# A change to a kernel

A Trainium2 kernel in raw Bass. Each change is traced through the code before it is run; then its result is given, and at the end why.

## The inputs

From the reference program:

~~~python
D_MODEL = 1024
BATCH = 1
SEQ = 256
DEPTH = 2
GRID_W = 64
CTX_LEN = 256
N_MIXERS = 2
N_A = (DEPTH + 1) // 2
N_B = DEPTH // 2
MLA_HEADS = 8
QK_NOPE = 128
QK_ROPE = 64
V_DIM = 128
QK_DIM = QK_NOPE + QK_ROPE
Q_LORA = 384
KV_LORA = 256
ROPE_THETA = 10000.0
Q_BLOCK = 128
GM_CHUNK = 128
GM_GROUPS = 8
GM_HALF = 2 * D_MODEL
GM_GROUP_DIM = GM_HALF // GM_GROUPS
FFN_HIDDEN = 4 * D_MODEL
N_MOD = 6
EPS = 1e-6
REL_BUCKETS = 32
REL_MAX_EXACT = 16
REL_MAX_DIST = 128
ATTN_HEADS = 8
GLA_HEADS = 4
GLA_DK = 64
GLA_DV = 128
GLA_RANK = 16
GLA_TAU = 16.0
GLA_CHUNK = 64
SWA_HEADS = ATTN_HEADS
SWA_KV_HEADS = 2
SWA_DH = 64
SWA_WINDOW = 128
MOBA_HEADS = ATTN_HEADS
MOBA_KV_HEADS = 2
MOBA_DH = 128
MOBA_BLOCK = 256
MOBA_TOPK = 3
MOBA_Q_CHUNK = 32
A_WIDTH = GLA_HEADS * GLA_DV
B_WIDTH = SWA_HEADS * SWA_DH
C_WIDTH = MOBA_HEADS * MOBA_DH
EVEN_WIDTH = A_WIDTH + B_WIDTH
EVEN_COLS = 2832
ODD_SPLITS = (C_WIDTH, MOBA_KV_HEADS * MOBA_DH, MOBA_KV_HEADS * MOBA_DH, C_WIDTH)
def setup_inputs(seed=0):
    out = dict(first_inputs(seed))
    for name, value in second_inputs(seed + 1).items():
        if name != "x":
            out[name + "_2"] = value
    return out
def setup_inputs(seed=0):
    import zlib
    import numpy as np
    out = dict(_drawn_inputs(seed))
    spreads = {}
    factors = {'ctx': 2.887,
     'norm_mix_g': 2.79,
     'mla_q_a_norm': 8.0,
     'mla_kv_a_norm': 8.0,
     'mla_q_norm': 8.0,
     'mla_k_norm': 8.0,
     'gm_ln_g': 4.91,
     'gm_ln_b': 8.0,
     'gm_bs': 4.926,
     'norm_gain_2': 3.822,
     'final_gain_2': 2.902,
     'rel_bias_2': 3.108,
     'gla_b_up_2': 3.451,
     'gla_norm_gain_2': 8.0,
     'swa_sinks_2': 8.0}
    for name, (base, spread) in spreads.items():
        noise = np.random.default_rng([zlib.crc32(name.encode()), seed]).standard_normal(out[name].shape)
        drawn = base * np.exp(spread * noise) if base else spread * noise
        out[name] = __import__('jax').numpy.asarray(drawn.astype(out[name].dtype))
    for name, factor in factors.items():
        out[name] = (out[name] * factor).astype(out[name].dtype)
    return out
~~~

## The kernel

This version passes the check below. Parts that the changes do not touch are left out, as marked.

~~~python
import numpy as np
from contextlib import ExitStack
import concourse.bass as bass
from concourse import mybir
P = 128
D = 1024
KT = D // P
S = 256
CTX = 256
SC = S + CTX
H = 8
Q_LORA, KV_LORA, ROPE = 384, 256, 64
# ... lines 13 to 20 left out
NEG = -1e30
# ... lines 22 to 37 left out
        self.chunk0, self.group0 = {}, {}
        self.after_chunk, self.after_group = [], []
# ... lines 40 to 57 left out
TOKEN_BANKS = {'even_av': (3, 7), 'odd_v': (3, 7)}
OUT_BANKS = ('even_out', 'odd_out')
def banks_of_groups(count):
    banks = []
# ... lines 62 to 93 left out
def build_program(nc, vecs, consts, gm_rows, c_rows, rel_ext, x_in, ctx_in, ada, weights,
                  gm_ws, gla_w_up, out):
    fp32, fp32r = mybir.dt.float32, mybir.dt.float32r
    ALU, ACT, AX = mybir.AluOpType, mybir.ActivationFunctionType, mybir.AxisListType
    ds = bass.ds
    count, split0 = Count(), split_base()
    chunk0, group0 = count.chunk0, count.group0
    after_chunk, after_group = count.after_chunk, count.after_group
# ... lines 102 to 106 left out
    with hold:
        def sb(name, shape, dt=fp32, stack=hold):
            return stack.enter_context(nc.sbuf_tensor(name, shape, dt))
        def sem(name):
            return hold.enter_context(nc.semaphore(name))
# ... lines 112 to 119 left out
        const = sb("const", [P, P + 18])
# ... lines 121 to 125 left out
        act_hi = sb("act_hi", [P, KT, S + 2], fp32r)
        act_lo = sb("act_lo", [P, KT, S + 2], fp32r)
        scaled = sb("scaled", [P, 2, S + 2])
        rstd_tok = sb("rstd_tok", [P, 4])
        tile_f32 = sb("tile_f32", [P, 4, S])
        sq = sb("sq", [P, KT, S])
        std = sb("std", [P, SC])
        rstd = sb("rstd", [P, SC])
        square_sum = sb("square_sum", [P, S])
        eps = sb("eps", [P, 1])
        ones = sb("ones", [P, P])
        mean = sb("mean", [P, P])
        small = sb("small", [P, 96])
        with ExitStack() as mla:
            with ExitStack() as first:
                in_f32 = sb("mla_in", [P, 2, SC], fp32, first)
                in_hi = sb("mla_in_hi", [P, 2, SC], fp32r, first)
# ... lines 143 to 149 stand in the diff
                sq_ctx = sb("sq_ctx", [P, KT, CTX], fp32, first)
# ... lines 151 to 165 stand in the diff
        bias = sb("bias", [P, 16, S], fp32, late)
        anti = sb("anti", [P, P], fp32, late)
        with ExitStack() as ffn:
            hid_hi = sb("hid_hi", [P, FFN // P, S], fp32r, ffn)
            hid_lo = sb("hid_lo", [P, FFN // P, S], fp32r, ffn)
# ... lines 171 to 226 left out
        bank = [hold.enter_context(nc.psum_tensor(f"bank{i}", [P, 512], fp32)) for i in range(8)]
        def width_of(c):
            return 6 * P if c < chunk0["kv_b_k"] else CW
        def V(name, a=0, n=None):
            lo, hi = vec_at[name]
            return vec[:, lo + a:hi if n is None else lo + a + n]
        ws_sum = sq[:, 0:4, :].rearrange("p a (b c) -> p (a b) c", c=P)
        bs_all = sq[:, 4:8, :].rearrange("p a (b c) -> p (a b) c", c=P)
        cq_hi, cq_lo = om_hi[:, 0:3, :], om_lo[:, 0:3, :]
        ckv_hi, ckv_lo = (t[:, 3:7, :].rearrange("p (k c) s -> p k (c s)", c=2) for t in (om_hi, om_lo))
        def squares_before(norm):
            return 8 * norm
# ... lines 239 to 245 stand in the diff
        def spread_bank(h):
            return 2 + h if h < 2 else h % 2
        def one_column(j):
            return const[:, P + 7 - j:P + 15 - j]
        small_in, x_in_sem, ctx_in_sem, rope_in = sem("small_in"), sem("x_loaded"), sem("ctx_loaded"), sem("rope_in")
        rows_in, const_in = sem("rows_in"), sem("const_in")
        first_in = [sem(f"first_in{i}") for i in range(2 * RING)]
        table_in, gm_in, masks_in = sem("table_in"), sem("gm_in"), sem("masks_in")
        raw_in = [sem(f"raw_in{i}") for i in range(RING)]
        ada_in = [sem(f"ada_in{i}") for i in range(RING)]
        weight_hi, weight_lo, matmul_steps = sem("weight_hi"), sem("weight_lo"), sem("matmul_steps")
        evacuated = sem("evacuated")
        split_src, split_hi, split_lo = sem("split_src"), sem("split_hi"), sem("split_lo")
        hid_squared = sem("hid_squared")
        silu_ready, silu_row_ready, ada_used, ada_added = (
            sem(n) for n in ("silu_ready", "silu_row_ready", "ada_used", "ada_added"))
        scale_done, gained, shift_used = sem("first_scale"), sem("first_gain"), sem("first_shift")
        ctx_squared, rstd_ready, x_normed = sem("ctx_squared"), sem("first_rstd"), sem("x_normed")
        in_src, in_hi_done, in_lo_done = sem("in_src"), sem("in_hi"), sem("in_lo")
        ckv_squared = sem("ckv_squared")
        setup = sem("setup")
        squared, square_sums, sums_ready, std_ready = (
            sem(n) for n in ("squared", "square_sums", "sums_ready", "std_ready"))
        dve_own, act_own = sem("dve_own"), sem("act_own")
        raw_hi, raw_lo, shift_hi, shift_lo, gains = (
            sem(n) for n in ("raw_hi", "raw_lo", "shift_hi", "shift_lo", "gains"))
        relu_ready, gated, std_tok, tok_scale = (
            sem(n) for n in ("relu_ready", "gated", "std_tok", "tok_scale"))
        cq_high, q_eps = sem("cq_high"), sem("q_eps")
# ... lines 275 to 283 stand in the diff
                 self.turned_read, self.values) = (
                    sem(f"{name}_{n}") for n in ("scores", "logits", "negmax", "probs", "normed",
                                                 "turned", "turned_read", "values"))
        latent, window, blocks = Attention("latent"), Attention("window"), Attention("blocks")
        table_sums, table_out, table_stored, table_skewed, bias_turned, bias_ready = (
            sem(n) for n in ("table_sums", "table_out", "table_stored", "table_skewed",
                             "bias_turned", "bias_ready"))
        ln_counted, ln_var, ln_std, v_normed, ws_sums, ws_sum_ready, mixed = (
            sem(n) for n in ("ln_counted", "ln_var", "ln_std", "v_normed", "ws_sums", "ws_sum_ready", "mixed"))
        g_z, g_z_ready, g_ln, g_cum, g_last, g_exp, g_factors, g_turned, g_tok = (
            sem("gla_" + n) for n in ("z", "z_ready", "ln", "cum", "last", "exp", "factors",
                                      "k_turned", "k_tok"))
        g_kv, g_state, g_att, g_att_ready, g_o, g_squared, g_sums, g_std, g_rstd, g_spread = (
            sem("gla_" + n) for n in ("kv", "state", "att", "att_ready", "o", "o_squared",
                                      "o_sums", "o_std", "o_rstd", "o_spread"))
        v_turned, v_tok, att_zero = sem("v_turned"), sem("v_tok"), sem("att_zero")
        out_ready, out_written = sem("out_ready"), sem("out_written")
# ... lines 301 to 305 left out
        def _(sp):
# ... lines 307 to 331 left out
            sp.dma_start(silu_row[:], c_rows[0].partition_broadcast(P)).then_inc(rows_in, 16)
            sp.dma_start(silu_ctx[:], c_rows[1].partition_broadcast(P)).then_inc(rows_in, 16)
            sp.dma_start(x[:], x_in).then_inc(x_in_sem, 16)
            sp.dma_start(ctx[:], ctx_in).then_inc(ctx_in_sem, 16)
# ... lines 336 to 344 left out
                load_weights(k - 2)
            load_shift(KT - 1)
            load_weights(KT - 2)
            load_weights(KT - 1)
            sp.dma_start(const[:], consts["const"]).then_inc(const_in, 16)
# ... lines 350 to 356 stand in the diff
                if 12 + a < 26:
                    load_weights(12 + a)
                load_ada(a)
            sp.wait_ge(latent.values, H)
            sp.dma_start(onehot[:], consts["onehot"]).then_inc(table_in, 16)
            sp.dma_start(rel[:], rel_ext).then_inc(table_in, 16)
            sp.dma_start(anti[:], consts["anti"]).then_inc(table_in, 16)
# ... lines 364 to 369 left out
            sp.wait_ge(table_out, 1)
            sp.dma_start(scratch.rearrange("(t h) d -> h t d", t=2), table[:]).then_inc(table_stored, 16)
            sp.wait_ge(table_stored, 16)
            skewed = bass.AP(scratch.tensor, 0, [[1, P], [MASKW, 16], [1, S]])
            sp.dma_start(bias[:], skewed).then_inc(table_skewed, 16)
# ... lines 375 to 398 left out
        def _(pe):
            def split_product(dst, w, a, start, stop, weights_move=False):
                if weights_move:
                    w, a = a, w
                pe.matmul(dst, w[0], a[0], start=start, stop=False)
                pe.matmul(dst, w[0], a[1], start=False, stop=False)
                return pe.matmul(dst, w[1], a[0], start=False, stop=stop)
            def weight(c, col, width):
                slot = c % RING
                return w_hi[:, slot, col:col + width], w_lo[:, slot, col:col + width]
            def project(name, k_tiles, a, width=S, tiles=KT, locals_=None, it=None, per=0, a_wait=None,
                        a_sem=split_lo, banks=2):
                c0, n0 = chunk0[name], group0[name]
                for i in (range(len(dict(STAGES)[name])) if locals_ is None else locals_):
                    pe.wait_ge(weight_lo, at(c0 + i + 1, it, 8))
                    for t in range(tiles):
                        g, k = divmod(i * tiles + t, k_tiles)
                        n = n0 + g
                        if k == 0 and (banks != 3 or g >= 3):
                            pe.wait_ge(evacuated, at(n + 1 - banks, it, per))
                        if g == 0 and a_wait is not None:
                            pe.wait_ge(a_sem, a_wait(k))
                        dst = bank[n % 2] if banks == 2 else bank[g % 3] if banks == 3 else bank[(g + 2) % 4]
                        last = split_product(dst[:, 0:width], weight(c0 + i, t * P, P), a(k),
                                             k == 0, k == k_tiles - 1)
                        if k == k_tiles - 1 or t == tiles - 1:
                            last.then_inc(matmul_steps, 1)
                    yield i
# ... lines 427 to 439 left out
            def run(stage):
                for _ in stage:
                    pass
# ... lines 443 to 468 left out
                return {"a_wait": lambda k: RAW[name] + k + 1, "a_sem": raw_lo, "banks": 4}
# ... lines 470 to 493 left out
            def first_projections(k):
                pe.wait_ge(weight_lo, k + 1)
                pe.wait_ge(in_lo_done, k + 1)
                for g in range(6):
                    tok = slice(CTX, SC) if g < 3 else slice(0, SC)
# ... lines 499 to 513 left out
            def low_rank_sums():
                for qt in range(2):
                    for k in range(3):
                        last = pe.matmul(bank[7][:, qt:qt + 1], sq[:, k, qt * P:(qt + 1) * P], ones[:, 0:1],
                                         start=k == 0, stop=k == 2)
                last.then_inc(lora_sums, 1)
            def latent_sums():
                pe.wait_ge(ckv_squared, 2)
                for k in range(2):
                    last = pe.matmul(bank[5][:], ones[:], sq_lora[:, k, :], start=k == 0, stop=k == 1)
                last.then_inc(lora_sums, 1)
# ... lines 525 to 570 stand in the diff
                for tt in range(4):
                    tok = slice(tt * P, (tt + 1) * P)
                    pe.wait_ge(evacuated, n0 + tt - 1)
                    for k in range(2):
                        last = split_product(bank[(n0 + tt) % 2][:], weight(c, k * 512, 512),
                                             (ckv_hi[:, k, tok], ckv_lo[:, k, tok]), k == 0, k == 1,
                                             weights_move=True)
# ... lines 578 to 595 stand in the diff
                    pe.wait_ge(latent.turned_read, u - 1)
                for kt in range(4):
                    last = pe.transpose(bank[6 + u % 2][:, kt * P:(kt + 1) * P],
                                        p_mla[:, u % 2, kt * P:(kt + 1) * P], ident)
                last.then_inc(latent.turned, 1)
            def latent_values(h):
                pe.wait_ge(latent.turned_read, 2 * h + 2)
                if h >= 2:
                    pe.wait_ge(split_src, split0["mla_o"] + h - 1)
                for kt in range(4):
# ... lines 606 to 621 stand in the diff
            run(project("mla_out", 8, lambda k: (om_hi[:, k, :], om_lo[:, k, :]),
                        a_wait=lambda k: split0["mla_o"] + k + 1))
            def rel_table():
                pe.wait_ge(table_in, 48)
# ... lines 626 to 628 left out
            def turn_biases(part):
                if part == 0:
                    pe.wait_ge(table_skewed, 16)
                for i in (2 * part, 2 * part + 1):
                    pe.matmul(bank[5 + i % 2][:], anti[:], bias[:, 2 * i:2 * i + 2, :],
                              start=True, stop=True).then_inc(bias_turned, 1)
            def ffn(up, down_, split, norm, then_turn):
                hidden = split0[split + "_hid"]
                stage = project(up, 8, act_and_shift, width=S + 2, locals_=range(8), per=8, **raw(split + "_in"))
# ... lines 638 to 657 left out
            stage = project("gm_u0", 8, act_and_shift, width=S + 2, **raw("gm_in"))
# ... lines 659 to 664 left out
            with pe.Fori(0, 2) as it:
                for b in range(2):
                    n = group0["gm_v"] + 2 * b
                    project_tokens("gm_v", range(4 * b, 4 * b + 4), (3 - 2 * b - 1, 3 - 2 * b), normed, 2, 512,
                                   it=it, groups=(at(n - 2, it, 4), at(n - 2, it, 4)),
                                   a_wait=(lambda k: split0["gm_in"] + k + 1) if b == 0 else None)
# ... lines 671 to 689 left out
            def scores(att_, heads, u):
                h, qt = divmod(u, 2)
                q, k_, _ = heads(h)
# ... lines 693 to 755 left out
                wait = {"a_wait": lambda k: RAW[stage_in] + k + 1, "a_sem": raw_lo}
# ... lines 757 to 891 left out
        def _(act):
            def convert(c, it=None, per=0):
                if c >= n_chunks:
                    return
                slot = c % RING
                act.wait_ge(raw_in[slot], at(16 * (1 + c // RING), it, 32))
                if c >= RING:
                    act.wait_ge(matmul_steps, at(after_chunk[c - RING], it, per))
                act.activation(w_hi[:, slot, 0:width_of(c)], raw[:, slot, 0:width_of(c)], ACT.Copy).then_inc(weight_hi, 1)
# ... lines 901 to 903 left out
            def evacuate(name, g, dst, func=ACT.Copy, scale=1.0, width=S, it=None, groups=0, steps=0,
                         bank_=None, square=None):
                n = group0[name] + g
                src = bank[n % 2 if bank_ is None else bank_][:, 0:width]
                act.wait_ge(matmul_steps, at(after_group[n], it, steps))
                if square is not None:
                    act.activation(square, src, ACT.Square)
                act.activation(dst, src, func, scale=scale).then_inc(evacuated, 1)
# ... lines 912 to 933 left out
            def beat(a, logits_, probs, turned, sinks, b):
# ... lines 935 to 942 left out
                if b < H:
                    for u in (2 * b, 2 * b + 1):
# ... lines 945 to 948 left out
                        last = act.activation(probs[:, u % 2, 0:w], logits_[:, u % 2, 0:w], ACT.Exp,
                                              bias=small[:, u:u + 1], accum_out=small[:, 16 + u:17 + u])
                        if sinks:
                            s = (u // 2 % 2) * 4 + u // 4
                            last = act.activation(small[:, 32 + u:33 + u], V("sinks", s, 1), ACT.Exp,
                                                  bias=small[:, u:u + 1])
# ... lines 955 to 968 left out
            for k in range(KT):
# ... lines 970 to 974 left out
                act.activation(in_f32[:, k % 2, CTX:SC], sq[:, k, :], ACT.Identity, scale=mod_in[:, KT + k, 0:1],
                               bias=mod_in[:, k, 0:1])
                act.wait_ge(x_normed, 2 * k + 2)
                act.activation(in_f32[:, k % 2, 0:CTX], ctx[:, k, :], ACT.Identity, scale=mod_in[:, KT + k, 1:2],
                               bias=mod_in[:, k, 1:2]).then_inc(in_src, 1)
# ... lines 980 to 982 left out
                act.activation(in_hi[:, k % 2, :], in_f32[:, k % 2, :], ACT.Copy).then_inc(in_hi_done, 1)
# ... lines 984 to 986 left out
            for g in range(3):
                act.wait_ge(matmul_steps, after_group[g])
                act.activation(sq[:, g, :], bank[g][:, 0:S], ACT.Square)
                act.activation(cq_hi[:, g, :], bank[g][:, 0:S], ACT.Copy, scale=V("q_a_norm", g, 1)).then_inc(cq_high, 1)
            act.wait_ge(evacuated, 3)
            evacuate("mla_in", 3, ckv[:, 0, :], width=SC, bank_=3)
            evacuate("mla_in", 4, ckv[:, 1, :], width=SC, bank_=4)
            evacuate("mla_in", 5, kpe[:], scale=V("k_g_rope"), width=SC, square=sq_lora[:, 2, :], bank_=5)
            convert(11)
            for i in range(6):
                for g in (2 * i, 2 * i + 1):
                    if g >= 8:
# ... lines 999 to 1021 stand in the diff
                                      scale=1.0 / QK, bias=eps_q[:, qt:qt + 1])
            last.then_inc(q_std, 1)
            root(std[0:H, :], bank[4][0:H, :], QK, k_sums, H, k_std)
# ... lines 1025 to 1037 stand in the diff
                    hv, qv = divmod(v, 2)
                    act.wait_ge(latent.turned, v + 1)
                    if hv >= 2:
                        act.wait_ge(latent.values, hv - 1)
                    act.activation(pt_mla[:, hv % 2, :, qv * P:(qv + 1) * P],
                                   bank[6 + v % 2][:].rearrange("p (k q) -> p k q", k=4),
                                   ACT.Copy).then_inc(latent.turned_read, 1)
                if u % 2 == 1 and h >= 2:
                    split(split0["mla_o"] + h - 2, om_hi[:, h - 2, :])
            for h in (H - 2, H - 1):
                split(split0["mla_o"] + h, om_hi[:, h, :])
            def output_projection(name, g_):
                for g in range(KT):
                    if g == KT - 1:
                        raw_tile(name, g, g_)
# ... lines 1053 to 1059 left out
            def bias_part(part):
                for i in (2 * part, 2 * part + 1):
                    act.wait_ge(bias_turned, i + 1)
                    act.activation(bias[:, 2 * i:2 * i + 2, :],
                                   bank[5 + i % 2][:].rearrange("p (a b) -> p a b", a=2),
                                   ACT.Copy).then_inc(bias_ready, 1)
# ... lines 1066 to 1069 left out
            def ffn(stage, norm_number, shift, g_, after_norm):
# ... lines 1071 to 1073 left out
                with act.Fori(0, 4) as it:
                    for g in range(8):
# ... lines 1076 to 1081 left out
                        act.activation(relu[:, g % 2, :], scaled[:, g % 2, 0:S], ACT.Relu,
                                       bias=scaled[:, g % 2, S:S + 1]).then_inc(relu_ready, 1)
# ... lines 1084 to 1109 left out
            for g in range(8):
                act.wait_ge(evacuated, group0["gm_u0"] + g + 1)
                act.activation(u_gm[:, g, :], scaled[:, g % 2, 0:S], ACT.Gelu,
                               bias=scaled[:, g % 2, S:S + 1]).then_inc(gated, 1)
                convert(chunk0["gm_u0"] + g + 4)
                split(split0["gm_in"] + g, s_hi[:, g, :])
            with act.Fori(0, 2) as it:
                for b in range(2):
                    for j in range(4):
                        if j == 3:
                            for tt in range(2):
                                evacuate("gm_v", 2 * b + tt, v_gm[:, tt, ds(it * 1024 + b * 512, 512)], ACT.Gelu,
                                         width=512, it=it, steps=10, bank_=2 * ((b + 1) % 2) + tt)
# ... lines 1123 to 1238 left out
        def _(dve):
            own = [0]
            def then(ins):
                own[0] += 1
                ins.then_inc(dve_own, 1)
                dve.wait_ge(dve_own, own[0])
            def convert(c, it=None):
                if c >= n_chunks:
                    return
                slot = c % RING
                dve.wait_ge(weight_hi, at(c + 1, it, 8))
                w = width_of(c)
                dve.tensor_tensor(w_lo[:, slot, 0:w], raw[:, slot, 0:w], w_hi[:, slot, 0:w].bitcast(fp32),
                                  ALU.subtract).then_inc(weight_lo, 1)
            def modulate(a):
                m, o = divmod(a, KT)
                dve.wait_ge(ada_in[a % RING], 16 * (a // RING + 1))
                dve.tensor_tensor_reduce(ada_raw[:, a % RING, :], ada_raw[:, a % RING, :], silu_row[:], 1.0,
                                         V("ada_b0", 2 * KT + a, 1), ALU.mult, ALU.add,
                                         mods[:, m, o:o + 1]).then_inc(ada_used, 1)
# ... lines 1259 to 1275 left out
            def normed_tile(i, src, g, rs, shift=None):
# ... lines 1277 to 1279 left out
                ins = dve.scalar_tensor_tensor(dst, src, g, rs, ALU.mult, ALU.mult)
# ... lines 1281 to 1292 left out
            def evacuate(name, g, dst, rows=P, width=S, it=None, groups=0):
                n = group0[name] + g
                dve.wait_ge(matmul_steps, at(after_group[n], it, groups))
                dve.tensor_tensor(dst, bank[bank_of[n] if name[0] in "eo" else (g + 2) % 4][0:rows, 0:width],
                                  rstd[0:rows, 0:width], ALU.mult).then_inc(evacuated, 1)
# ... lines 1298 to 1340 left out
            for number, tok in ((1, slice(CTX, SC)), (2, slice(0, CTX))):
                dve.wait_ge(std_ready, number)
                dve.reciprocal(rstd[:, tok], std[:, tok]).then_inc(rstd_ready, 1)
# ... lines 1344 to 1347 left out
            modulate(0)
            convert(8)
            convert(9)
            convert(10)
            for g in range(3):
                dve.wait_ge(cq_high, g + 1)
                dve.scalar_tensor_tensor(cq_lo[:, g, :], bank[g][:, 0:S], V("q_a_norm", g, 1),
                                         cq_hi[:, g, :].bitcast(fp32), ALU.mult, ALU.subtract).then_inc(evacuated, 1)
# ... lines 1356 to 1422 stand in the diff
                if sinks:
                    total = small[:, 64 + u:65 + u]
# ... lines 1425 to 1448 stand in the diff
                    dve.wait_ge(split_lo, i - 3)
                    dve.tensor_copy(tile_f32[:, i % 4, :], bank[2 + h % 2][:, 0:S]).then_inc(split_src, 1)
            modulation(0)
            modulation(1)
            modulation(2)
            gain_of(2, mods[:, SCALE1, :], V("norm_ffn_g", 0, KT))
# ... lines 1455 to 1464 left out
            dve.memset(rstd[:, S:S + 2], 1.0).then_inc(relu_ready, 2)
# ... lines 1466 to 1528 left out
            for t in range(GM // P):
                ins = dve.scalar_tensor_tensor((bs_all if t % 2 else mix_bias)[:, t // 2, :], ws_sum[:, t // 2, :],
# ... lines 1531 to 1766 left out
def constants():
    const = np.zeros((P, P + 18), np.float32)
# ... lines 1769 to 1773 left out
    tok = np.arange(S)
    row, col = (tok // 64).astype(np.float32), (tok % 64).astype(np.float32)
# ... lines 1776 to 1782 left out
    rope = np.zeros((P, P + 2 * S), np.float32)
    for r in range(2):
        f = slice(r * ROPE, (r + 1) * ROPE)
        rope[f, f] = rotation.T
# ... lines 1787 to 1802 left out
def tiles(w, n_out=None):
# ... lines 1804 to 1815 left out
def kernel(**inputs):
# ... lines 1817 to 1823 left out
    both = lambda v: np.concatenate([v, v])
    q_g, k_g = a["mla_q_norm"][0], a["mla_k_norm"][0]
    vecs = {
        "c": cols(a["c"][0]), "c_ctx": cols(a["c_ctx"]), "ada_b0": cols(a["ada_b"][0]),
        "ada_b1": cols(a["ada_b"][1].reshape(6, D)[[1, 0, 2, 3, 4, 5]].reshape(-1)), "norm_mix_g": cols(a["norm_mix_g"].reshape(-1)),
        "norm_ffn_g": cols(a["norm_ffn_g"].reshape(-1)), "q_a_norm": cols(a["mla_q_a_norm"][0]),
        "kv_a_norm": cols(a["mla_kv_a_norm"][0]), "q_g_nope": cols(q_g[:P]), "q_g_rope": cols(both(q_g[P:])),
        "k_g_nope": cols(k_g[:P]), "k_g_rope": cols(both(k_g[P:])), "gm_ln_g": cols(a["gm_ln_g"][0]),
        "gm_ln_b": cols(a["gm_ln_b"][0]), "norm_gain_2": cols(a["norm_gain_2"].reshape(-1)),
        "final_gain": cols(a["final_gain_2"]), "gla_b_up": cols(a["gla_b_up_2"][0]),
        "gla_gain": cols(a["gla_norm_gain_2"][0]),
        "sinks": np.broadcast_to(a["swa_sinks_2"][0][None], (P, H)),
# ... lines 1836 to 1842 stand in the diff
    w_e, w_o = a["w_in_even_2"][0], a["w_in_odd_2"][0]
    aq, ak, av, down, a_gate, bq, bk, bv, b_gate = np.split(
        w_e, np.cumsum([256, 256, 512, 16, 512, 512, 128, 128]), 1)
    def paired(w):
        return w.reshape(-1, 2, 4, 64).transpose(0, 2, 1, 3).reshape(-1, 512)
    w_out_e = a["w_out_even_2"][0]
    w_out_e = np.concatenate([paired(w_out_e[512:].T).T, w_out_e[:512]], 0)
    down = np.concatenate([down, np.zeros((D, P - 16), down.dtype)], 1)
    cq, ck, cv, c_gate = np.split(w_o, np.cumsum([1024, 256, 256]), 1)
    gm_in = a["gm_w_in"][0]
    weights = np.concatenate([
# ... lines 1854 to 1882 left out
    consts = constants()
# ... lines 1884 to 1889 left out
    build_program(nc, consts=const_args, out=out, **args)
# ... lines 1891 to 1894 left out
~~~

## The check

Each version is built for the chip and then run in the instruction-level simulator with its race detector on. The run must end, and the outputs must be finite and agree with the reference within bounds. A version can fail by a data race, a semaphore race, a deadlock, NaN or inf, wrong values, a read of memory that it has not written, or a refusal by the build. The simulator fills memory that was never written with NaN and refuses most reads of bytes that still belong to an earlier tile. The race detector takes semaphore waits and drains, with what follows from them, as order. Queue order serves between TensorE's matmuls and transposes, except in the row-tile case below; on another engine it does not order a compute instruction's write after an earlier compute instruction's read, whatever the distance. It also counts as data races, when nothing orders them, two engines on one PSUM bank and 32-partition quadrant, reads included; two matmuls from different row tiles of one tiling mode into one bank and quadrant; and two Pool instructions in which different Q7 cores both read or both write the same 16 partitions, the cores being counted from each operand's start partition. A wait on an engine's compute instruction covers its earlier compute instructions. Most reads of SBUF or PSUM bytes last written under another tensor's name are refused, padding included.

## Change 1, to the kernel above

~~~diff
--- before.py
+++ after.py
@@ -143,7 +143,7 @@
                 in_lo = sb("mla_in_lo", [P, 2, SC], fp32r, first)
                 ada_more = sb("ada_more", [P, 4, CW], fp32, first)
                 unused = sb("products", [P, CW], fp32, first)
-            kn = sb("kn", [P, H, SC], fp32, mla)
+            kn_hi = sb("kn_hi", [P, H, SC], fp32r, mla)
             v_mla = sb("v_mla", [P, 4, H * P], fp32, mla)
             with ExitStack() as first:
                 ctx = sb("ctx", [P, KT, CTX], fp32, first)
@@ -151,15 +151,18 @@
                 ckv = sb("ckv", [P, 2, SC], fp32, first)
                 sq_lora = sb("sq_lora", [P, 3, SC], fp32, first)
                 silu_ctx = sb("silu_ctx", [P, CW], fp32, first)
-            qn = sb("qn", [P, H, S], fp32, mla)
-            qr = sb("qr", [P, H // 2, S], fp32, mla)
-            kr = sb("kr", [P, H // 2, SC], fp32, mla)
+            kn_lo = sb("kn_lo", [P, H, SC], fp32r, mla)
+            qr_hi = sb("qr_hi", [P, H // 2, S], fp32r, mla)
+            qr_lo = sb("qr_lo", [P, H // 2, S], fp32r, mla)
+            kpe_hi = sb("kpe_hi", [P, SC], fp32r, mla)
+            kpe_lo = sb("kpe_lo", [P, SC], fp32r, mla)
+            k_rstd_hi = sb("k_rstd_hi", [H, SC], fp32r, mla)
+            k_rstd_lo = sb("k_rstd_lo", [H, SC], fp32r, mla)
             p_mla = sb("p_mla", [P, 2, SC], fp32, mla)
             pt_mla = sb("pt_mla", [P, 2, 4, S], fp32, mla)
             om_hi = sb("om_hi", [P, KT, S], fp32r, mla)
             om_lo = sb("om_lo", [P, KT, S], fp32r, mla)
-            kpe = sb("kpe", [P, SC], fp32, mla)
-            rope = sb("rope", [P, P + 2 * S], fp32, mla)
+            heads = sb("heads", [H, H], fp32r, mla)
             q_scale = sb("q_scale", [P, 2, 2, H], fp32, mla)
             gqk = sb("gqk", [P, 1], fp32, mla)
         late = hold.enter_context(ExitStack())
@@ -239,7 +242,11 @@
         def sq_k(h):
             return sq[:, 2 * (h % 4):2 * (h % 4) + 2, :].rearrange("p a b -> p (a b)")
         ident = const[:, 0:P]
+        qn_hi, qn_lo = act_hi[:, :, 0:S], act_lo[:, :, 0:S]
+        qr, kpe = pt_mla[:, 0], pt_mla[:, 1, 0:2, :].rearrange("p a b -> p (a b)")
+        logit_mla = (scaled[:].rearrange("p a b -> p (a b)")[:, 0:SC], std[:])
         mods_flat = mods[:].rearrange("p m k -> p (m k)")
+        rope = p_mla[:].rearrange("p a b -> p (a b)")[:, S:2 * S + P + S]
         rot, cos, sin = rope[:, 0:P], rope[:, P:P + S], rope[:, P + S:P + 2 * S]
         def first_ada(o):
             return (ada_raw if o % 8 < RING else ada_more)[:, o % RING, :]
@@ -275,9 +282,12 @@
         lora_sums, lora_std, lora_rstd = sem("lora_sums"), sem("lora_std"), sem("lora_rstd")
         q_sums, q_sums_read, q_sum_added, q_std, q_ready = (
             sem(n) for n in ("q_sums", "q_sums_read", "q_sum_added", "q_std", "q_ready"))
-        rotated, k_squared, k_sums, k_std, k_rstd, k_spread, k_ready = (
-            sem(n) for n in ("rotated", "k_squared", "k_sums", "k_std", "k_rstd",
-                             "k_spread", "k_ready"))
+        rotated, k_squared, k_sums, k_std, k_inverse, k_rstd_high, k_rstd, k_spread = (
+            sem(n) for n in ("rotated", "k_squared", "k_sums", "k_std", "k_inverse", "k_rstd_high", "k_rstd",
+                             "k_spread"))
+        q_high, gqk_ready, k_high, kpe_turned, kpe_high, kpe_ready, qr_turned, qr_high, heads_ready = (
+            sem(n) for n in ("q_high", "gqk_ready", "k_high", "kpe_turned", "kpe_high", "kpe_ready", "qr_turned",
+                             "qr_high", "heads_ready"))
         class Attention:
             def __init__(self, name):
                 (self.scores, self.logits, self.negmax, self.probs, self.normed, self.turned,
@@ -350,7 +360,7 @@
             for a in range(4):
                 load_ada(a)
                 load_weights(8 + a)
-            sp.dma_start(rope[:], consts["rope"]).then_inc(rope_in, 16)
+            sp.dma_start(rope, consts["rope"]).then_inc(rope_in, 16)
             for c in range(12, 16):
                 load_weights(c)
             for a in range(4, ADA_EARLY):
@@ -525,46 +535,67 @@
                 pe.matmul(bank[4][0:H, :], ones[0:ROPE, 0:H], sq_lora[0:ROPE, 2, :], start=True, stop=False)
             def query_sums(i):
                 pe.wait_ge(evacuated, group0["q_b"] + i + 1)
-                n, col, sel = (1, i, ones[:, 0:1]) if i < H else (2, H + 2 * (i - H), const[:, P + 16:P + 18])
+                n, col, sel = (1, i - 4, ones[:, 0:1]) if i >= 4 else (2, H + 2 * i, const[:, P + 16:P + 18])
                 for qt in range(2):
                     at_ = qt * 2 * H + col
                     last = pe.matmul(bank[6][:, at_:at_ + n], sq[:, (i + 3) % 8, qt * P:(qt + 1) * P], sel,
                                      start=True, stop=True)
                 last.then_inc(q_sums, 1)
-            stage = project("q_b", 3, lambda k: (cq_hi[:, k, :], cq_lo[:, k, :]), tiles=6,
-                            a_wait=lambda k: k + 1, a_sem=evacuated, banks=3)
-            for i in stage:
+            def query_group(g):
+                n, c = group0["q_b"] + g, chunk0["q_b"] + g // 2
+                pe.wait_ge(weight_lo, c + 1)
+                if g >= 3:
+                    pe.wait_ge(evacuated, n - 3)
+                for k in range(3):
+                    pe.wait_ge(evacuated, k + 1)
+                    last = split_product(bank[g % 4][:, 0:S], weight(c, (g % 2 * 3 + k) * P, P),
+                                         (cq_hi[:, k, :], cq_lo[:, k, :]), k == 0, k == 2)
+                last.then_inc(matmul_steps, 1)
+            for i in range(6):
+                query_group(2 * i)
+                query_group(2 * i + 1)
                 if i == 0:
                     low_rank_sums()
+                    pe.wait_ge(const_in, 16)
                 if i > 0:
                     query_sums(2 * i - 2)
                     query_sums(2 * i - 1)
                 if i == 1:
                     latent_sums()
-            pe.wait_ge(const_in, 16)
             query_sums(10)
             query_sums(11)
-            stage = project("kv_b_k", 2, lambda k: (ckv_hi[:, k, :], ckv_lo[:, k, :]), width=SC,
-                            a_wait=lambda k: split0["ckv"] + 4)
-            next(stage)
             pe.wait_ge(rope_in, 16)
             pe.wait_ge(q_eps, 1)
+            pe.wait_ge(lora_std, 1)
             for p_ in range(4):
                 pe.matmul(bank[5 + p_ // 2 * 2][:, (p_ % 2) * S:(p_ % 2 + 1) * S], rot, qr[:, p_, :],
                           start=True, stop=True)
             pe.matmul(bank[3][:, 0:S], rot, kpe[:, CTX:SC], start=True, stop=True).then_inc(rotated, 1)
-            run(stage)
-            for h in range(H):
+            def key_sums(h):
                 pe.wait_ge(k_squared, h + 1)
                 pe.matmul(bank[4][0:H, :], one_column(h), sq_k(h), start=False,
                           stop=h == H - 1).then_inc(k_sums, 1)
+            pe.wait_ge(split_lo, split0["ckv"] + 4)
+            for h in range(H):
+                n, c = group0["kv_b_k"] + h, chunk0["kv_b_k"] + h // 4
+                pe.wait_ge(weight_lo, c + 1)
+                pe.wait_ge(evacuated, n - 1)
+                for k in range(2):
+                    last = split_product(bank[n % 2][:], weight(c, (h % 4 * 2 + k) * P, P),
+                                         (ckv_hi[:, k, :], ckv_lo[:, k, :]), k == 0, k == 1)
+                last.then_inc(matmul_steps, 1)
+                if h >= 2:
+                    key_sums(h - 2)
+            key_sums(H - 2)
+            key_sums(H - 1)
             def key_spread(h):
                 if h in (2, 3):
                     pe.wait_ge(evacuated, group0["kv_b_v"] + 8)
                 elif h > 3:
-                    pe.wait_ge(k_ready, h - 1)
-                pe.matmul(bank[spread_bank(h)][:], ident[0:H, h:h + 1].to_broadcast([H, P]), rstd[0:H, :],
-                          start=True, stop=True).then_inc(k_spread, 1)
+                    pe.wait_ge(latent.logits, 2 * h - 2)
+                head = heads[:, h:h + 1].to_broadcast([H, P])
+                pe.matmul(bank[spread_bank(h)][:], head, k_rstd_hi[:], start=True, stop=False)
+                pe.matmul(bank[spread_bank(h)][:], head, k_rstd_lo[:], start=False, stop=True).then_inc(k_spread, 1)
             for i in range(2):
                 c, n0 = chunk0["kv_b_v"] + i, group0["kv_b_v"] + 4 * i
                 pe.wait_ge(weight_lo, c + 1)
@@ -578,18 +609,19 @@
                     last.then_inc(matmul_steps, 1)
                     if 4 * i + tt == 4:
                         pe.wait_ge(k_rstd, 1)
+                        pe.wait_ge(heads_ready, 1)
                         key_spread(0)
                         key_spread(1)
             def latent_scores(u):
                 h, qt = divmod(u, 2)
                 r = slice((h % 2) * ROPE, (h % 2 + 1) * ROPE)
                 tok = slice(qt * P, (qt + 1) * P)
-                pe.wait_ge(k_ready, h + 1)
                 if u >= 2:
-                    pe.wait_ge(latent.probs, u - 1)
-                pe.matmul(bank[4 + u % 2][:], qn[:, h, tok], kn[:, h, :], start=True, stop=False)
-                pe.matmul(bank[4 + u % 2][:], qr[r, h // 2, tok], kr[r, h // 2, :],
-                          start=False, stop=True).then_inc(latent.scores, 1)
+                    pe.wait_ge(latent.logits, u - 1)
+                q, k_ = (qn_hi[:, h, tok], qn_lo[:, h, tok]), (kn_hi[:, h, :], kn_lo[:, h, :])
+                split_product(bank[4 + u % 2][:], q, k_, True, False)
+                q, k_ = (qr_hi[r, h // 2, tok], qr_lo[r, h // 2, tok]), (kpe_hi[r, :], kpe_lo[r, :])
+                split_product(bank[4 + u % 2][:], q, k_, False, True).then_inc(latent.scores, 1)
             def latent_turn(u):
                 pe.wait_ge(latent.normed, u + 1)
                 if u >= 2:
@@ -606,16 +638,17 @@
                     last = pe.matmul(bank[2 + h % 2][:, 0:S], v_mla[:, kt, h * P:(h + 1) * P],
                                      pt_mla[:, h % 2, kt, :], start=kt == 0, stop=kt == 3)
                 last.then_inc(latent.values, 1)
+            pe.wait_ge(kpe_ready, 1)
             pe.wait_ge(q_ready, 1)
+            pe.wait_ge(k_std, 1)
             latent_scores(0)
             latent_scores(1)
-            key_spread(2)
             for u in range(2 * H):
-                if u % 2 == 1 and u // 2 + 3 < H:
-                    key_spread(u // 2 + 3)
                 if u + 2 < 2 * H:
                     latent_scores(u + 2)
                 latent_turn(u)
+                if u % 2 == 1 and u // 2 + 2 < H:
+                    key_spread(u // 2 + 2)
                 if u % 2 == 0 and u > 0:
                     latent_values(u // 2 - 1)
             latent_values(H - 1)
@@ -999,23 +1032,37 @@
                         act.wait_ge(q_sums, g - 7)
                     if g == 5:
                         act.wait_ge(lora_sums, 1)
-                    if g < H:
-                        evacuate("q_b", g, qn[:, g, :], square=sq[:, (g + 3) % 8, :], bank_=g % 3)
+                    if g < 4:
+                        evacuate("q_b", g, qr[:, g, :], scale=V("q_g_rope"), square=sq[:, (g + 3) % 8, :], bank_=g)
                     else:
-                        evacuate("q_b", g, qr[:, g - H, :], scale=V("q_g_rope"), square=sq[:, (g + 3) % 8, :],
-                                 bank_=g % 3)
+                        act.wait_ge(matmul_steps, after_group[group0["q_b"] + g])
+                        act.activation(sq[:, (g + 3) % 8, :], bank[g % 4][:, 0:S], ACT.Square)
+                        act.activation(qn_hi[:, g - 4, :], bank[g % 4][:, 0:S], ACT.Copy).then_inc(q_high, 1)
                 convert(chunk0["q_b"] + i + 4)
                 if i == 1:
                     root(std[:], bank[5][:], KV_LORA, lora_sums, 2, lora_std)
+                    act.wait_ge(const_in, 16)
+                    act.activation(heads[:], ident[0:H, 0:H], ACT.Copy).then_inc(heads_ready, 1)
                 if i == 4:
                     for k in range(4):
                         split(split0["ckv"] + k, ckv_hi[:, k // 2, (k % 2) * S:(k % 2 + 1) * S])
             act.wait_ge(q_sums, 12)
             act.activation(small[:, 0:32], bank[6][:, 0:32], ACT.Copy).then_inc(q_sums_read, 1)
-            for i in range(2):
-                for g in range(4 * i, 4 * i + 4):
-                    evacuate("kv_b_k", g, kn[:, g, :], width=SC)
-                convert(chunk0["kv_b_k"] + i + 4)
+            act.wait_ge(gqk_ready, 1)
+            for h in range(H):
+                n = group0["kv_b_k"] + h
+                act.wait_ge(matmul_steps, after_group[n])
+                if h >= 4:
+                    act.wait_ge(k_sums, h - 3)
+                act.activation(sq_k(h), bank[n % 2][:], ACT.Square).then_inc(k_squared, 1)
+                act.activation(kn_hi[:, h, :], bank[n % 2][:], ACT.Copy, scale=gqk[:]).then_inc(k_high, 1)
+                if h % 4 == 3:
+                    convert(chunk0["kv_b_k"] + h // 4 + 4)
+                if h == 4:
+                    act.wait_ge(kpe_turned, 1)
+                    act.activation(kpe_hi[:], kpe, ACT.Copy).then_inc(kpe_high, 1)
+            act.wait_ge(qr_turned, 1)
+            act.activation(qr_hi[:], qr, ACT.Copy).then_inc(qr_high, 1)
             act.wait_ge(q_sum_added, 1)
             for qt in range(2):
                 last = act.activation(q_scale[:, 0, qt, :], small[:, 32 + qt * H:32 + (qt + 1) * H], ACT.Sqrt,
@@ -1025,13 +1072,16 @@
             for i in range(2):
                 for tt in range(4):
                     evacuate("kv_b_v", 4 * i + tt, v_mla[:, tt, i * 512:(i + 1) * 512], width=512)
+                if i == 0:
+                    act.wait_ge(k_inverse, 1)
+                    act.activation(k_rstd_hi[:], rstd[0:H, :], ACT.Copy).then_inc(k_rstd_high, 1)
                 convert(chunk0["kv_b_v"] + i + 4)
             for u in range(2 * H):
                 h, qt = divmod(u, 2)
                 act.wait_ge(latent.negmax, u + 1)
                 if u >= 2:
                     act.wait_ge(latent.turned, u - 1)
-                act.activation(p_mla[:, u % 2, :], bank[4 + u % 2][:], ACT.Exp, bias=small[:, 48 + u:49 + u],
+                act.activation(p_mla[:, u % 2, :], logit_mla[u % 2], ACT.Exp, bias=small[:, 48 + u:49 + u],
                                scale=q_scale[:, 0, qt, h:h + 1],
                                accum_out=small[:, 64 + u:65 + u]).then_inc(latent.probs, 1)
                 for v in ([u - 1] if u > 0 else []) + ([u] if u == 2 * H - 1 else []):
@@ -1356,67 +1406,88 @@
             for k in range(2):
                 dve.wait_ge(evacuated, 4 + k)
                 dve.tensor_tensor(sq_lora[:, k, :], ckv[:, k, :], ckv[:, k, :], ALU.mult).then_inc(ckv_squared, 1)
+            def query_low(h):
+                g = 4 + h
+                dve.wait_ge(q_high, h + 1)
+                dve.wait_ge(evacuated, group0["q_b"] + g)
+                dve.tensor_tensor(qn_lo[:, h, :], bank[g % 4][:, 0:S], qn_hi[:, h, :].bitcast(fp32),
+                                  ALU.subtract).then_inc(evacuated, 1)
             modulate(1)
             convert(11)
             dve.wait_ge(lora_sums, 1)
             dve.tensor_scalar(eps_q[:], bank[7][:, 0:2], EPS / Q_LORA, EPS * EPS, ALU.mult, ALU.add).then_inc(q_eps, 1)
             modulate(2)
             convert(12)
-            then(dve.tensor_tensor(gqk[:], V("q_g_nope"), V("k_g_nope"), ALU.mult))
-            modulate(3)
+            dve.tensor_tensor(gqk[:], V("q_g_nope"), V("k_g_nope"), ALU.mult).then_inc(gqk_ready, 1)
+            convert(13)
+            query_low(0)
+            query_low(1)
             dve.wait_ge(lora_std, 1)
             dve.reciprocal(rstd[:], std[:]).then_inc(lora_rstd, 1)
-            convert(13)
+            query_low(2)
             dve.wait_ge(lora_rstd, 1)
             for k in range(4):
                 tok = slice((k % 2) * S, (k % 2 + 1) * S)
                 normed_tile(split0["ckv"] + k, ckv[:, k // 2, tok], V("kv_a_norm", k // 2, 1), rstd[:, tok])
+                if k == 1:
+                    query_low(3)
             convert(14)
+            query_low(4)
+            convert(15)
+            query_low(5)
+            modulate(3)
+            convert(16)
+            query_low(6)
+            query_low(7)
             modulate(4)
-            convert(15)
-            modulate(5)
-            convert(16)
-            modulate(6)
             convert(17)
             dve.wait_ge(q_sums_read, 1)
             dve.tensor_tensor(small[:, 32:48].rearrange("p (q h) -> p q h", q=2),
                               small[:, 0:32].rearrange("p (q s h) -> p q s h", q=2, s=2)[:, :, 0, :],
                               small[:, 0:32].rearrange("p (q s h) -> p q s h", q=2, s=2)[:, :, 1, :],
                               ALU.add).then_inc(q_sum_added, 1)
-            for h in range(H):
-                dve.wait_ge(evacuated, group0["kv_b_k"] + h + 1)
-                if h >= 4:
-                    dve.wait_ge(k_sums, h - 3)
-                dve.tensor_tensor(sq_k(h), kn[:, h, :], kn[:, h, :], ALU.mult).then_inc(k_squared, 1)
-                if h == 3:
-                    convert(18)
-                    modulate(7)
-                    modulate(8)
-                    modulate(9)
-            convert(19)
-            dve.wait_ge(rotated, 1)
-            dve.wait_ge(rope_in, 16)
+            def key_low(h):
+                n = group0["kv_b_k"] + h
+                dve.wait_ge(k_high, h + 1)
+                dve.scalar_tensor_tensor(kn_lo[:, h, :], bank[n % 2][:], gqk[:], kn_hi[:, h, :].bitcast(fp32),
+                                         ALU.mult, ALU.subtract).then_inc(evacuated, 1)
             def rotate(p_):
                 v = qr[:, p_, :] if p_ < 4 else kpe[:, CTX:SC]
                 r = bank[5 + p_ // 2 * 2][:, (p_ % 2) * S:(p_ % 2 + 1) * S] if p_ < 4 else bank[3][:, 0:S]
                 dve.tensor_tensor(p_mla[:, 0, 0:S], r, sin, ALU.mult)
                 then(dve.tensor_tensor(v, v, cos, ALU.mult))
-                then(dve.tensor_tensor(v, v, p_mla[:, 0, 0:S], ALU.add))
-            rotate(4)
-            dve.wait_ge(k_std, 1)
-            dve.reciprocal(rstd[0:H, :], std[0:H, :]).then_inc(k_rstd, 1)
-            for p_ in range(4):
-                rotate(p_)
+                return dve.tensor_tensor(v, v, p_mla[:, 0, 0:S], ALU.add)
+            dve.wait_ge(rope_in, 16)
+            for h in range(H):
+                key_low(h)
+                if h == 0:
+                    dve.wait_ge(rotated, 1)
+                    rotate(4).then_inc(kpe_turned, 1)
+                    dve.wait_ge(kpe_turned, 1)
+                if h in (1, 2, 4):
+                    then(rotate((0, 0, 1, 0, 2)[h]))
+                if h == 3:
+                    convert(18)
+                if h == 5:
+                    rotate(3).then_inc(qr_turned, 1)
+                if h == 6:
+                    dve.wait_ge(kpe_high, 1)
+                    dve.tensor_tensor(kpe_lo[:], kpe, kpe_hi[:].bitcast(fp32), ALU.subtract).then_inc(kpe_ready, 1)
+            modulate(5)
+            convert(19)
             dve.wait_ge(q_std, 1)
             then(dve.reciprocal(q_scale[:, 1], q_scale[:, 0]))
             then(dve.tensor_scalar(q_scale[:, 0], q_scale[:, 1], QK ** -0.5, None, ALU.mult))
-            dve.tensor_scalar(q_scale[:, 1], q_scale[:, 0], -1.0, None, ALU.mult).then_inc(q_ready, 1)
-            dve.wait_ge(q_ready, 1)
-            def final_key(h):
-                r = slice((h % 2) * ROPE, (h % 2 + 1) * ROPE)
-                dve.wait_ge(k_spread, h + 1)
-                dve.scalar_tensor_tensor(kn[:, h, :], kn[:, h, :], gqk[:], bank[spread_bank(h)][:], ALU.mult, ALU.mult)
-                dve.tensor_tensor(kr[r, h // 2, :], kpe[r, :], bank[spread_bank(h)][r, :], ALU.mult).then_inc(k_ready, 1)
+            then(dve.tensor_scalar(q_scale[:, 1], q_scale[:, 0], -1.0, None, ALU.mult))
+            dve.wait_ge(qr_high, 1)
+            dve.tensor_tensor(qr_lo[:], qr, qr_hi[:].bitcast(fp32), ALU.subtract).then_inc(q_ready, 1)
+            dve.wait_ge(k_std, 1)
+            dve.reciprocal(rstd[0:H, :], std[0:H, :]).then_inc(k_inverse, 1)
+            modulate(6)
+            dve.wait_ge(k_rstd_high, 1)
+            dve.tensor_tensor(k_rstd_lo[:], rstd[0:H, :], k_rstd_hi[:].bitcast(fp32), ALU.subtract).then_inc(k_rstd, 1)
+            modulate(7)
+            convert(20)
             def normalise(a, u, dst, sinks=False, rows=64):
                 dve.wait_ge(a.probs, u + 1)
                 total = small[:, rows + u:rows + u + 1]
@@ -1425,24 +1496,24 @@
                     then(dve.tensor_tensor(total, small[:, rows + u:rows + u + 1], small[:, 32 + u:33 + u], ALU.add))
                 then(dve.reciprocal(small[:, 80 + u:81 + u], total))
                 dve.tensor_scalar(dst, dst, small[:, 80 + u:81 + u], None, ALU.mult).then_inc(a.normed, 1)
-            final_key(0)
-            final_key(1)
             for u in range(2 * H + 4):
                 h, qt = divmod(u, 2)
                 if u < 2 * H:
                     dve.wait_ge(latent.scores, u + 1)
-                    then(dve.reduce_max(small[:, u:u + 1], bank[4 + u % 2][:], AX.X))
+                    dve.wait_ge(k_spread, h + 1)
+                    if u >= 2:
+                        dve.wait_ge(latent.probs, u - 1)
+                    dve.tensor_tensor_reduce(logit_mla[u % 2], bank[4 + u % 2][:], bank[spread_bank(h)][:], 1.0, NEG,
+                                             ALU.mult, ALU.max, small[:, u:u + 1]).then_inc(latent.logits, 1)
+                    dve.wait_ge(latent.logits, u + 1)
                     dve.tensor_tensor(small[:, 48 + u:49 + u], small[:, u:u + 1], q_scale[:, 1, qt, h:h + 1],
                                       ALU.mult).then_inc(latent.negmax, 1)
                 if 1 <= u <= 2 * H:
                     normalise(latent, u - 1, p_mla[:, (u - 1) % 2, :])
                 if u < 2 * H:
-                    if qt == 0 and h + 2 < H:
-                        final_key(h + 2)
-                    if u < 2:
-                        convert(20 + u)
-                    else:
-                        modulate(8 + u)
+                    if u == 0:
+                        convert(21)
+                    modulate(8 + u)
                 if qt == 0 and 2 <= h < H + 2:
                     i = split0["mla_o"] + h - 2
                     dve.wait_ge(latent.values, h - 1)
@@ -1836,7 +1907,7 @@
     }
     vecs = np.ascontiguousarray(np.concatenate([vecs[name] for name, _ in VECS], 1))
     wq_b = a["mla_wq_b"][0].reshape(Q_LORA, H, QK)
-    wq_b = np.concatenate([wq_b[:, :, :P].reshape(Q_LORA, -1), wq_b[:, :, P:].reshape(Q_LORA, -1)], 1)
+    wq_b = np.concatenate([wq_b[:, :, P:].reshape(Q_LORA, -1), wq_b[:, :, :P].reshape(Q_LORA, -1)], 1)
     wkv_a = a["mla_wkv_a"][0]
     wkv_a = np.concatenate([wkv_a, wkv_a[:, KV_LORA:]], 1)
     wkv_b = a["mla_wkv_b"][0].reshape(KV_LORA, H, 2, P)
~~~

### Trace

1. The hunks in order.
   - SBUF: `kn` becomes `kn_hi`; new `kn_lo`, `qr_hi/lo`, `kpe_hi/lo`, `k_rstd_hi/lo`, `heads`; `qn`, `kr`, and the standalone `qr`, `kpe` and `rope` go.
   - Views: `qn_hi/lo` on `act_hi/lo`, `qr`/`kpe` on `pt_mla`, `rope` on `p_mla`, `logit_mla` on `scaled` and `std`.
   - Semaphores: `k_ready` goes; `k_inverse`, `k_rstd_high`, `q_high`, `gqk_ready`, `k_high`, `kpe_*`, `qr_*`, `heads_ready` come.
   - SP: rope DMA into the view.
   - PE: `query_group` on banks g%4, a hand-written `kv_b_k` loop with `key_sums`, split scores, split `key_spread`.
   - ACT: squares and high parts; the `kv_b_k` evacuation is gone from ACT.
   - DVE: `query_low`, `key_low` (which now increments `evacuated`), interleaved rotations, logits by `tensor_tensor_reduce`.
   - Host: `wq_b` rope columns first.

2. Overlap with the `first` stack. Its visible tensors are ctx 0–8192, sq_ctx –16384, ckv –20480, sq_lora –26624, silu_ctx –30720 bytes. The new layout is kn_lo 0–16384, qr_hi –20480, qr_lo –24576, kpe_hi –26624, kpe_lo –28672, k_rstd_hi –30720, k_rstd_lo –32768, p_mla –36864, pt_mla –45056.
   - Does the rope DMA, which has no printed wait, hit live bytes? p_mla starts at 32768, past 30720, so no.
   - The early `qr` and `kpe` evacuations land in pt_mla, also clear.
   - kpe_hi covers sq_lora[:,2], last read by PE in `latent_sums`. ACT writes it after `kpe_turned`, which DVE gives after `rotated`, a later PE instruction. Ordered.
   - Growth is 61604 against about 53892 bytes; the total cannot be formed from the printed lines.

3. `query_group`, g=0..11, banks 0..3. g=0 writes bank 0 after `evacuated >= 1`, meaning `cq_lo` of bank 0 is done. g=3 (n=9) waits 6, so mla_in's bank 3 is read. g=4 waits 7, so g=0 is out. g=11 waits n-3 = 14, so g=7 is out.
   Increments come from ACT for g=0..3 and DVE for g=4..11. DVE's `dve.wait_ge(evacuated, group0["q_b"] + g)` with g=4 waits for all ACT increments first, so the handover is ordered. The same pattern stands earlier: `act.wait_ge(evacuated, 3)` before ACT's group 3.

4. `kv_b_k`, h=0..7. PE waits `evacuated >= n - 1`. ACT squares and writes kn_hi (`k_high`); DVE then does `key_low`, which waits `k_high` and increments `evacuated`. ACT and DVE reads of one bank are therefore ordered. Entry: query_sums(11) waits for all 12 q_b counts, so the first `key_low` increment follows them.

5. Handover from `kv_b_k` (DVE increments) to `kv_b_v` (ACT increments). Let n0 = group0["kv_b_v"]. Is there an order between `key_low(7)` and ACT's first kv_b_v increment?
   - PE, tt=0: `pe.wait_ge(evacuated, n0 + tt - 1)` is >= n0-1, which needs key_low(0..6) only. The other wait is `weight_lo >= c+1`. The first q_b chunk is 8, so kv_b_k is 14–15 and kv_b_v 16–17; convert(16) stands before the key loop on DVE and does not cover key_low(7).
   - PE writes bank n0%2 and raises `matmul_steps`.
   - ACT before `evacuate("kv_b_v", 0, ...)` waits on `matmul_steps`, `k_sums`, `kpe_turned`, `qr_turned`, `q_sum_added`. `qr_turned` comes from DVE at h==5; `k_sums` comes from PE after ACT's own `k_squared`. Nothing covers key_low(6)'s successor. Converts 18 and 19 wait on loads and `matmul_steps`, not on that DVE instruction. No `act.wait_ge(evacuated, ...)` stands here.
   - DVE meanwhile does at h==6 `dve.wait_ge(kpe_high, 1)` and the kpe_lo subtract, and only then key_low(7).

6. Following it: after key_low(6) the count is n0-1. Two increments are now unordered: DVE's key_low(7) and ACT's kv_b_v 0. Either brings `evacuated` to n0. PE at tt=1 waits `evacuated >= n0`, meant as "h=7's bank is free". If ACT's increment meets it, PE overwrites bank (n0+1)%2 while `key_low(7)` still reads it. In the old code all these increments were ACT's, in order; moving the `kv_b_k` ones to DVE removed that. This wait can be met by different increments.

7. `key_spread`: h=0,1 use banks 2,3 after `k_rstd`; h=2,3 use banks 0,1 after `evacuated >= n0+8`, all sixteen key and value counts. h=4 waits `logits >= 6`, covering units 4 and 5 of head 2, which used bank 0. These close. `heads` is written by ACT after `const_in` and PE waits `heads_ready`.

8. Logits: `dve.tensor_tensor_reduce(logit_mla[u % 2], bank[4 + u % 2][:], bank[spread_bank(h)][:], ...)`. Both tensor inputs are PSUM. The Trainium skill's PSUM page says that a VectorE instruction may take at most one tensor input from PSUM; given two, the second reads as zeros with no error. On the chip the logits would be zero. Whether the builder refuses this or the simulator reproduces it cannot be settled from the printed lines; the skill reports no error, which speaks against a refusal. Either way this instruction runs after step 6's wait.

9. Remaining reuse. `std` as logits for u=1: the reciprocal that reads it feeds `k_inverse`, ACT answers with `k_rstd_high`, and DVE waits on that before writing. `logit_mla` reuse waits `latent.probs >= u-1`. p_mla over rope: ACT's first Exp follows `negmax`, long after the rotations. Exp reads `logit_mla` only, so `latent.logits` suffices to free banks 4 and 5. The swapped `wq_b` columns match g<4 as rope. Deadlock: `k_inverse` needs `k_std`, which ACT gives before kv_b_v; PE's key_spread(0) needs `k_rstd`, raised after ACT's first four value evacuations. No cycle.

10. Ranking: the unordered `evacuated` increments at the `kv_b_k`/`kv_b_v` boundary are met first in the run and do not depend on timing for detection. The two-PSUM operand comes next, as a build refusal or wrong values. The forecast is a semaphore race on `evacuated`.

Verdict before the run: it fails with a semaphore race (chance of passing: 7 in 100).

### Result

The version was refused by the build.

~~~text
AssertionError: custom_op TENSOR_TENSOR_REDUCE_MULT_MAX: in0 and in1 are both PSUM; copy one to SBUF first
  line 1961, in kernel: build_program(nc, consts=const_args, out=out, **args)
  line 1288, in build_program: @block.vector
  line 1506, in _: dve.tensor_tensor_reduce(logit_mla[u % 2], bank[4 + u % 2][:], bank[spread_bank(h)][:], 1.0, NEG,
~~~

## Trying a fix

Step 8 found this: at line 1506 `in0` is `bank[4 + u % 2][:]` and `in1` is `bank[spread_bank(h)][:]`, both PSUM. One must reach SBUF first; `sq_k(h)` is idle there. Steps 5 and 6's unordered `evacuated` handover is hidden behind the refusal and is mended too.

~~~diff
--- before.py
+++ after.py
@@ -1070,4 +1070,5 @@
             last.then_inc(q_std, 1)
             root(std[0:H, :], bank[4][0:H, :], QK, k_sums, H, k_std)
+            act.wait_ge(evacuated, group0["kv_b_v"])
             for i in range(2):
                 for tt in range(4):
@@ -1504,5 +1505,7 @@
                     if u >= 2:
                         dve.wait_ge(latent.probs, u - 1)
-                    dve.tensor_tensor_reduce(logit_mla[u % 2], bank[4 + u % 2][:], bank[spread_bank(h)][:], 1.0, NEG,
+                    if qt == 0:
+                        then(dve.tensor_copy(sq_k(h), bank[spread_bank(h)][:]))
+                    dve.tensor_tensor_reduce(logit_mla[u % 2], bank[4 + u % 2][:], sq_k(h), 1.0, NEG,
                                              ALU.mult, ALU.max, small[:, u:u + 1]).then_inc(latent.logits, 1)
                     dve.wait_ge(latent.logits, u + 1)
~~~

The product now has one PSUM input. `k_spread` follows every `key_sums` read of `sq`, and `latent.logits` orders each reuse of a slot, so no space is added. ACT's new wait places its value increments after `key_low(7)`, which needs nothing ACT does later, so no cycle appears. What remains is likely in left-out lines: another early or late user of `scaled`, `std` or `sq`, or a hidden fault elsewhere in this large change. Chance of passing: 66 in 100.

The patched version failed with a data race.

~~~text
RaceCondition: Single-core race (core 0)
WRITE(onehot) without proper synchronization with prior op READ(om_lo) which is PE instruction #687, but this WRITE is only synchronized with PE instructions through #682. The current op is SDMA packets on HWDGE queue of SP (qSPDynamicHW) engines 0,1,2,3,4,5,6,7,8,9,10 (#73 on engine 0).
Prior Instruction I-1554 :  PE Matmult out=[dt.float32@bank0_set:[[512, 128], [1, 256]]] in=[dt.float32r@om_lo_set+256:[[2048, 128], [1, 256]], dt.float32r@w_hi_set+2176:[[4096, 128], [1, 128]]] start_tensor_calc=False stop_tensor_calc=False tile_size=(128, 128) tile_position=(0, 0) 
[cut]
~~~

### A second try, on top of the first

The first fault is gone; another that it hid now shows. SP waits `latent.values` H, the end of `latent_values(H - 1)`, likely PE #682, then loads `onehot`. PE #687 is likely `mla_out`'s fifth matmul, `w[0]` by `a[1]` at k=1: `om_lo_set+256`. The message is cut after it. The change grew the tensors before `p_mla` from 53248 to 65536 bytes, so `om_lo` went from 73728-81920 to 86016-94208, likely under `onehot`. `om_lo` outlives that wait; `p_mla` and `pt_mla` do not. The repair must keep `om_hi` and `om_lo` off those bytes. Placed before `p_mla`, they regain 65536-81920. A longer SP wait could deadlock, since ACT likely converts chunk 26 before `mla_out` ends.

~~~diff
--- before.py
+++ after.py
@@ -159,8 +159,8 @@
             k_rstd_hi = sb("k_rstd_hi", [H, SC], fp32r, mla)
             k_rstd_lo = sb("k_rstd_lo", [H, SC], fp32r, mla)
+            om_hi = sb("om_hi", [P, KT, S], fp32r, mla)
+            om_lo = sb("om_lo", [P, KT, S], fp32r, mla)
             p_mla = sb("p_mla", [P, 2, SC], fp32, mla)
             pt_mla = sb("pt_mla", [P, 2, 4, S], fp32, mla)
-            om_hi = sb("om_hi", [P, KT, S], fp32r, mla)
-            om_lo = sb("om_lo", [P, KT, S], fp32r, mla)
             heads = sb("heads", [H, H], fp32r, mla)
             q_scale = sb("q_scale", [P, 2, 2, H], fp32, mla)
~~~

The space total is unchanged. `om_hi` and `om_lo` stand where they stood in the passing kernel, still above the 63488 bytes that the `first` tensors reach. What now lies under `onehot` is `pt_mla` and its neighbours, whose last uses precede `latent.values` H through `turned_read` and `normed`. The run had already passed the attention. Left-out late tensors, and wrong values seen only at the end, remain the risk. Chance of passing: 81 in 100.

The patched version passed the check.

The patched version passes, though it was not run on a chip. It cures the operand fault by a DVE copy, and the `onehot` race by layout alone. It gives up a direct read of the spread bank, and ACT's value evacuations now wait for `key_low(7)`. No run tested that wait alone. The place of `onehot` and ACT's conversion of chunk 26 were guesses at left-out lines; the pass does not show the deadlock.

## Why change 1 failed

The deciding rule is the builder's: at most one of the two tensor inputs may be PSUM. The Trainium skill's PSUM page gives the same limit for a VectorE instruction, but says that a second PSUM input reads as zeros with no error, so the builder refuses what the chip would not report. Before the change, `final_key` multiplied one SBUF operand by one spread bank, and `reduce_max` read one score bank.

The second fault has its own rule. Bytes given to a later tensor may be written only after every use of the earlier tensor on them. The wait on `latent.values` covers the attention, but not `mla_out`, which still reads `om_hi` and `om_lo`. Before the change those two likely ended below `onehot`, so the wait was enough; after it `om_lo` reached bytes that `onehot` takes.

On a chip. The build refuses this version, so no program exists and nothing reaches a chip.

The trace in hindsight. Step 8 quoted the deciding line and the right rule, then erred: "the skill reports no error, which speaks against a refusal". That the chip reports nothing says nothing about what the builder asserts, and the check lists a refusal by the build as a failure. Its close, that either way "this instruction runs after step 6's wait", is false too: under a refusal nothing runs. Step 10 then ranked by order of execution, "met first in the run". A build refusal comes before any run, so an operand that the rules forbid should have stood first.

Step 2 compared the new layout with the `first` stack and noted the growth, but took it only as a space total. It did not ask which later tensor would take the bytes that `om_lo` had moved to, and while which reads were still to come.

The semaphore race of steps 5 and 6 was never run alone. The printed code supports it: `key_low(7)` and ACT's first value evacuation both bring `evacuated` to `group0["kv_b_v"]` with no order between them. The patched version does not have it: `act.wait_ge(evacuated, group0["kv_b_v"])` now stands before ACT's value evacuations. Step 10's claim that its detection does not depend on timing was not shown.

To carry over. When a change gives a VectorE instruction two tensor inputs, check where both live: at most one may be in PSUM. Two PSUM inputs to `tensor_tensor_reduce` are refused while building, which comes ahead of any race found in the same change. When a change moves or grows tensors in a stack, check which later tensors take the bytes they now cover, and whether the wait before each such tensor's first write covers the last use of those bytes.
